# A change to a kernel

A Trainium2 kernel in raw Bass. Each change is traced through the code before it is run; then its result is given, and at the end why.

## The inputs

From the reference program:

~~~python
D_MODEL = 1024
BATCH = 1
SEQ = 512
DEPTH = 1
D_SSM = 512
SSM_GROUP = 16
N_SSM_GROUPS = D_SSM // SSM_GROUP
SSM_STATE = 64
D_ATTN = 512
HEAD_DIM = 64
N_HEADS = D_ATTN // HEAD_DIM
D_MIX = D_SSM + D_ATTN
D_IN = D_SSM + 3 * D_ATTN
MOBA_BLOCK = 256
MOBA_TOPK = 3
Q_CHUNK = 32
N_BUCKETS = 32
MAX_DISTANCE = 128
N_MEM = 256
X_HEADS = 4
X_HEAD_DIM = 128
D_X = X_HEADS * X_HEAD_DIM
D_FF = 2816
CONV_W = 3
EPS = 1e-6
NEG = -1e30
kernel_name = 'hybrid_s5_moba_memxattn_convffn'
~~~

The reference program's inputs, by name, type and shape:

~~~text
x: float32 [1, 512, 1024]
mem: float32 [1, 256, 1024]
norm_mix: float32 [1, 1024]
w_in: float32 [1, 1024, 2048]
attn_qn: float32 [1, 64]
attn_kn: float32 [1, 64]
ssm_lam_re: float32 [1, 32, 64]
ssm_lam_im: float32 [1, 32, 64]
ssm_log_step: float32 [1, 32]
ssm_b_re: float32 [1, 32, 64, 16]
ssm_b_im: float32 [1, 32, 64, 16]
ssm_c_re: float32 [1, 32, 16, 64]
ssm_c_im: float32 [1, 32, 16, 64]
ssm_d: float32 [1, 512]
ssm_w_glu: float32 [1, 512, 512]
ssm_b_glu: float32 [1, 512]
gnorm_ssm: float32 [1, 512]
gnorm_attn: float32 [1, 512]
w_out: float32 [1, 1024, 1024]
rel_bias: float32 [32, 8]
norm_xattn: float32 [1, 1024]
norm_mem: float32 [1, 1024]
x_wq: float32 [1, 1024, 512]
x_wkv: float32 [1, 1024, 1024]
x_wo: float32 [1, 512, 1024]
x_qn: float32 [1, 128]
x_kn: float32 [1, 128]
norm_ffn: float32 [1, 1024]
ffn_w_up: float32 [1, 1024, 5632]
ffn_conv_w: float32 [1, 3, 1, 5632]
ffn_conv_b: float32 [1, 5632]
ffn_w_down: float32 [1, 2816, 1024]
~~~

## The kernel

This version passes the check below. Parts that the changes do not touch are left out, as marked.

~~~python
import math
from contextlib import ExitStack
import numpy as np
import concourse.bass as bass
from concourse import mybir
T = 512
TT = T // 128
D = 1024
KD = D // 128
DS = 512
G, CG, NS = 32, 16, 64
GP = G // 2
H, HD = 8, 64
M = 256
MT = M // 128
XH, XD = 4, 128
# ... lines 17 to 23 left out
QG = 8
NQ = G // QG
# ... lines 26 to 30 left out
COL = {}
_at = 0
for _n, _k in GAINS:
    COL[_n] = _at
    _at += _k
NG = _at
U_SSM, U_Q, U_K, U_V, U_MK, U_MV = 0, 4, 8, 12, 16, 20
U_GLU, U_OUT, U_XQ, U_XO, U_UP, U_DOWN = 24, 26, 34, 38, 42, 86
U_OA = U_OUT + 4
# ... lines 40 to 52 stand in the diff
TURN3 = 2 * math.pi - TURN1 - TURN2
TOP = 3.141592
# ... lines 55 to 68 left out
def layer(nc, A, out):
# ... lines 70 to 76 left out
    with ctx:
        def sb(name, shape, dt=f32):
            return ctx.enter_context(nc.sbuf_tensor(name, shape, dt))
        def sem(name):
            return ctx.enter_context(nc.semaphore(name))
        wring = sb("wring", [128, 4, 2, 1024], f32r)
        xs = sb("xs", [128, 2, KD, T], f32r)
# ... lines 84 to 86 left out
        ones = sb("ones", [128, 1])
        lsrow = sb("lsrow", [GP, 2])
        relb = sb("relb", [NB + 1, H])
        gcol = sb("gcol", [128, NG])
        ccol = sb("ccol", [128, 4, 2 * FT])
        lam = sb("lam", [128, 3 * GP])
        nmix = sb("nmix", [128, KD])
        sp = sb("sp", [128, 24, GP])
# ... lines 95 to 103 stand in the diff
        def region(at, *dims):
            n = int(np.prod(dims))
            v = F[:, at:at + n]
            if len(dims) == 1:
                return v
            names = "abcd"[:len(dims)]
            return v.rearrange(f"p ({' '.join(names)}) -> p {' '.join(names)}",
                               **{k: d for k, d in zip(names, dims)})
        ph = region(0, 2, GP, NC)
        w1 = region(2048, 2, 2, 512)
        bias = region(0, H, 512)
        R0 = 4096
# ... lines 116 to 122 left out
        ptmp = region(R0 + 8960, 2, 576)
        yb = region(R0 + 10112, 512)
        bmat = region(R0 + 10112, 2, GP, CG)
# ... lines 126 to 136 stand in the diff
        uT = region(R1, NQ, T)
        xv = region(R1, MT, 512)
# ... lines 139 to 143 left out
        qk = region(R1 + 2048, TT, 512)
        sg = region(R1 + 2048, 4, 512)
# ... lines 146 to 148 left out
        vrow = region(R1 + 4096, TT, 512)
        mrow = region(R1 + 4096, 2048)
        R2 = R1 + 6144
# ... lines 152 to 160 stand in the diff
        ccol_flat = ccol[:, :, :].rearrange("p a b -> p (a b)")
        pb = [ctx.enter_context(nc.psum_tensor(f"pb{i}", [128, 512], f32)) for i in range(8)]
# ... lines 163 to 170 left out
        t_in = [sem(f"t_in{q}") for q in range(NQ)]
        sy_out = [sem(f"sy_out{q}") for q in range(NQ)]
        y_in = [sem(f"y_in{q}") for q in range(NQ)]
        h_in, gffn_in = sem("h_in"), sem("gffn_in")
# ... lines 175 to 181 stand in the diff
        unit_used = sem("unit_used")
        bank_full = [sem(f"bank_full{i}") for i in range(8)]
        bank_free = [sem(f"bank_free{i}") for i in range(8)]
        act_hi, act_lo = sem("act_hi"), sem("act_lo")
        sq_done = sem("sq_done")
        ms_ready = sem("ms_ready")
        rs_ready, pow_ready = sem("rs_ready"), sem("pow_ready")
        xn_ready = sem("xn_ready")
# ... lines 190 to 196 left out
        mem_ready, zz_ready = sem("mem_ready"), sem("zz_ready")
        gelu_ready, glu_in, hb_ready = sem("gelu_ready"), sem("glu_in"), sem("hb_ready")
# ... lines 199 to 204 stand in the diff
        uses, fills = {}, [0] * 8
        def use(bank, name):
            uses[name] = (bank, fills[bank])
            fills[bank] += 1
        def plan():
# ... lines 210 to 223 left out
            for q in range(NQ):
                use(4, f"w1r{q}"); use(5, f"w1i{q}"); use(6, f"ka{q}"); use(7, f"kb{q}")
                use(4, f"vr{q}"); use(5, f"vi{q}")
                if q > 0:
# ... lines 228 to 240 stand in the diff
            for t in range(TT):
# ... lines 242 to 260 left out
        DONE = {m: f"u{m}" for m in range(4)}
# ... lines 262 to 265 left out
        def wait_unit(eng, u, r=0):
            if u in DONE:
                bank, n = uses[DONE[u]]
                eng.wait_ge(bank_full[bank], r + (n + 1))
            else:
                eng.wait_ge(unit_used, r * 4 + sum(v not in DONE for v in range(u + 1)))
        def fill(pe, name, r=0):
            bank, n = uses[name]
            if n > 0:
                pe.wait_ge(bank_free[bank], r + n)
            return pb[bank]
        def filled(ins, name):
            ins.then_inc(bank_full[uses[name][0]], 1)
        def read(eng, name, r=0):
            bank, n = uses[name]
            eng.wait_ge(bank_full[bank], r + (n + 1))
            return pb[bank]
        def drained(ins, name):
            ins.then_inc(bank_free[uses[name][0]], 1)
# ... lines 285 to 303 stand in the diff
        w_in = A["w_in"][0].rearrange("(k p) n -> p k n", p=128)
# ... lines 305 to 354 left out
        def load_chunk(eng, c, r=0):
# ... lines 356 to 367 left out
        def split_hi(act, u, r=0):
# ... lines 369 to 375 left out
            if g is None:
                ins = nc.scalar.activation(w_unit(u, 0), raw_unit(u), ACT.Copy)
            else:
                for k in range(2):
                    ins = nc.scalar.activation(w_unit(u, 0)[:, k, :], raw_unit(u)[:, k, :], ACT.Copy,
                                               scale=gcol[:, g + k:g + k + 1])
            ins.then_inc(hi_done, 1)
        def split_lo(dve, u, r=0):
            dve.wait_ge(hi_done, r * 4 + (u + 1))
            g = unit_gain(u)
            if g is None:
                ins = nc.vector.tensor_tensor(w_unit(u, 1), raw_unit(u), w_unit(u, 0).bitcast(f32), ALU.subtract)
            else:
                for k in range(2):
                    ins = nc.vector.scalar_tensor_tensor(
                        out=w_unit(u, 1)[:, k, :], in0=raw_unit(u)[:, k, :], scalar=gcol[:, g + k:g + k + 1],
                        in1=w_unit(u, 0)[:, k, :].bitcast(f32), op0=ALU.mult, op1=ALU.subtract)
            ins.then_inc(lo_done, 1)
        def split_next(eng, split, i, j):
            if isinstance(i, int) and i == FT // 2 - 1:
                split(eng, U_DOWN + j)
            else:
                split(eng, U_UP + 4 + j, i)
        def mm3(ps, lh, ll, rh, rl_, first, last):
# ... lines 400 to 407 stand in the diff
        for n, k, _ in EV:
            EVC[n] = at
            at += k
        sq = sb("sq", [128, at])
        ms = sb("ms", [128, at])
        rs = sb("rs", [128, at])
        rt = sb("rt", [128, 2, 32])
# ... lines 415 to 421 stand in the diff
        n_sq = [0]
        def row_square(act, event, t, row):
            if n_sq[0] > 0:
# ... lines 425 to 431 stand in the diff
        @block.sync
        def _(sync):
# ... lines 434 to 448 left out
            sync.dma_start(qk[0:NB + 1, 3, 0:384], A["buckets"]).then_inc(relb_in, 16)
# ... lines 450 to 547 left out
        def _(pool):
            n_step = [0]
            def link(ins):
                n_step[0] += 1
                ins.then_inc(pool_step, 1)
                pool.wait_ge(pool_step, n_step[0])
            def mul(o, a, b):
                return nc.gpsimd.tensor_tensor(o, a, b, ALU.mult)
            def cmul(o_re, o_im, a_re, a_im, b_re, b_im, t1, t2, sign=ALU.add):
                mul(t1, a_re, b_re)
                link(mul(t2, a_im, b_im))
                link(nc.gpsimd.tensor_tensor(o_re, t1, t2, ALU.subtract))
# ... lines 560 to 566 stand in the diff
                .then_inc(ident_ok, 1)
# ... lines 568 to 616 left out
            def pow_event(i):
                name, w, _ = EV[i]
                pool.wait_ge(ms_ready, i + 1)
                nc.gpsimd.tensor_tensor(ev(rs, name), ev(ms, name), mhalf[:, 0:w], ALU.pow).then_inc(pow_ready, 1)
# ... lines 621 to 660 left out
            pool.wait_ge(sq_done, TT)
# ... lines 662 to 669 left out
            w1p_table(3)
# ... lines 671 to 689 stand in the diff
            n_step = [0]
            def link(ins):
                n_step[0] += 1
                ins.then_inc(act_step, 1)
                act.wait_ge(act_step, n_step[0])
            def A_(o, i, f, **k):
                return nc.scalar.activation(o, i, f, **k)
            def inv_root(name):
                act.wait_ge(ms_ready, EVN[name] + 1)
                w = EV[EVN[name]][1]
                link(A_(rt[:, 0, 0:w], ev(ms, name), ACT.Ln))
                A_(ev(rs, name), rt[:, 0, 0:w], ACT.Exp, scale=-0.5).then_inc(rs_ready, 1)
            def x_half_hi(half, ds):
                for d in ds:
                    p = read(act, f"x{'ac'[half]}{d // 2}")
                    A_(xs[:, 0, d, half * 256:half * 256 + 256], p[:, d % 2 * 256:d % 2 * 256 + 256], ACT.Copy,
                       scale=nmix[:, d:d + 1]).then_inc(act_hi, 1)
# ... lines 707 to 732 left out
            for i, name in enumerate(("cr", "cm")):
                p = read(act, name)
                for half in range(2):
                    rows = slice(half * NS, (half + 1) * NS)
                    src = p[rows, :].rearrange("p (a b c) -> p a b c", b=2, c=CG)[:, :, half, :]
                    ins = A_(cmat[rows, i], src, ACT.Copy)
                    if i == 0:
                        ins = A_(cmat[rows, 2], src, ACT.Copy, scale=-1.0)
                drained(ins, name)
            act.wait_ge(mem_in, 16 * MT)
            for t in range(MT):
                row_square(act, "mem", t, memr[:, t, :])
            drained(A_(xbc, read(act, "xb")[:, :], ACT.Copy), "xb")
            split_hi(act, U_Q + 1)
# ... lines 747 to 758 stand in the diff
                drained(A_(dst, src(read(act, name)), ACT.Copy), name)
# ... lines 760 to 770 left out
            def y_out(q):
                if q >= 1:
                    act.wait_ge(sy_out[q - 1], 16)
                for b, n in enumerate("eo"):
                    drained(A_(yb.rearrange("p (a b k) -> p a b k", b=2, k=NC)[:, :, b, :],
                               read(act, f"y{n}{q}")[:, 0:QP * NC].rearrange("p (a k) -> p a k", a=QP), ACT.Copy),
                            f"y{n}{q}")
            def rows(name, dst, tiles=range(TT)):
                for t in tiles:
                    c = EVC["x"] + t
                    p = read(act, f"{name}{t}")
                    ins = A_(dst[:, t, :], p[:, :], ACT.Copy, scale=rs[:, c:c + 1])
                    if name in head_sq:
                        ins = A_(head_sq[name][:, t, :], p[:, :], ACT.Square, scale=rs[:, c:c + 1])
                    drained(ins, f"{name}{t}")
            def m_hi(i):
                p = read(act, f"m{i}")
                for j in range(2):
                    c = COL["norm_mem"] + 2 * i + j
                    A_(bs[:, 0, i * 512 + j * M:i * 512 + (j + 1) * M], p[:, j * M:(j + 1) * M], ACT.Copy,
# ... lines 791 to 799 stand in the diff
                           ACT.Copy, scale=gcol[:, c:c + 1]), f"kt{t}")
# ... lines 801 to 810 left out
            A_(ph[:, 0], turn_at[0], ACT.Sin, scale=-2 * math.pi, bias=quart[:, 0:1]).then_inc(ph_ready, 1)
# ... lines 812 to 822 left out
            weights_in(1)
# ... lines 824 to 830 stand in the diff
                qt_evac(t)
            rows("k", qk, (0, 1))
# ... lines 833 to 859 left out
            def mem_rows(name, dst, t):
                c = EVC["mem"] + t
# ... lines 862 to 879 stand in the diff
            act.wait_ge(mem_ready, 1)
# ... lines 881 to 898 stand in the diff
                    m = GLU_AT.index(s - 2)
                    if m == 0:
                        act.wait_ge(hb_ready, 1)
                    drained(A_(sg[:, m, :], read(act, f"z{m}")[:, :], ACT.Tanh, scale=0.5, bias=hbglu[:, m:m + 1]), f"z{m}")
# ... lines 903 to 906 left out
                if s - 4 in GLU_AT:
                    c = GLU_AT.index(s - 4)
                    act.wait_ge(y2_ready, c + 1)
# ... lines 910 to 918 stand in the diff
            def h_square(name, last_add, event, i, t):
# ... lines 920 to 932 left out
            def qx_rows(t):
                c = EVC["x2"] + t
                drained(A_(qk[:, t, :], read(act, f"qx{t}")[:, :], ACT.Copy, scale=rs[:, c:c + 1]), f"qx{t}")
# ... lines 936 to 1003 left out
        def _(dve):
            n_step, n_hi = [0], [0]
            def link(ins):
                n_step[0] += 1
                ins.then_inc(dve_step, 1)
                dve.wait_ge(dve_step, n_step[0])
            V = nc.vector
            def tt(o, a, b, op):
                return V.tensor_tensor(o, a, b, op)
# ... lines 1013 to 1016 left out
            def lo_of(src, hi, lo, g=1.0):
                n_hi[0] += 1
                dve.wait_ge(act_hi, n_hi[0])
                return stt(lo, src, g, hi.bitcast(f32), ALU.mult, ALU.subtract)
            def mean_sq(name):
                n, eps = EV[EVN[name]][2], 4 * EPS if name == "ss" else EPS
                ts(ev(ms, name), ev(sq, name), 1.0 / n, eps, ALU.mult, ALU.add).then_inc(ms_ready, 1)
            def root(name, ready=None):
# ... lines 1025 to 1027 left out
                else:
                    dve.wait_ge(pow_ready, EVN[name] + (EVN[name] < EVN["q"]))
# ... lines 1030 to 1038 left out
            def head_event(name, src, tiles, heads, pre, last=True):
                for t in tiles:
                    at = t if pre == name else t - tiles[0]
                    after_drain(dve, f"{pre}{t}")
# ... lines 1043 to 1049 stand in the diff
                if last:
                    mean_sq(name)
            def head_rows(name, src, tiles, heads, width):
                root(name)
                for t in tiles:
                    c = EVC[name] + (t - tiles[0]) * heads
                    v = src[:, t, :].rearrange("p (h n) -> p h n", h=heads)
                    tt(v, v, rs[:, c:c + heads].unsqueeze(2).to_broadcast([128, heads, width]), ALU.mult)\
                        .then_inc(xn_ready, 1)
            V.memset(ones[:, :], 1.0).then_inc(ones_ok, 1)
# ... lines 1060 to 1063 left out
            V.memset(relb[NB:NB + 1, :], NEG).then_inc(relb_ok, 1)
            p = read(dve, "nmix")
            drained(V.tensor_copy(nmix[:, :], p[:, 0:KD]), "nmix")
            after_drain(dve, "nmix")
            c = lambda i: sp[:, i, :]
            def x_half_lo(half, ds):
                for d in ds:
# ... lines 1071 to 1074 left out
                    ins = lo_of(p[:, d % 2 * 256:d % 2 * 256 + 256], xs[:, 0, d, at], xs[:, 1, d, at],
# ... lines 1076 to 1236 left out
            V.memset(bias[:, :, 0:256], 0.0).then_inc(far_zero, 1)
# ... lines 1238 to 1242 left out
            def normalise(bank, l0, heads, width, t):
                p = read(dve, bank)
                link(V.reciprocal(rl[:, 0:heads], lsum[:, l0:l0 + heads]))
                drained(tt(yrow[:, t, :].rearrange("p (h n) -> p h n", h=heads),
                           p[:, :].rearrange("p (h n) -> p h n", h=heads),
                           rl[:, 0:heads].unsqueeze(2).to_broadcast([128, heads, width]), ALU.mult), bank)
                after_drain(dve, bank)
# ... lines 1250 to 1258 stand in the diff
            def g_residual(n):
                residual(f"g{n // 2}{n % 2}", n // 2, n % 2, rs[:, EVC["ss"] + n // 2:EVC["ss"] + n // 2 + 1])
            def logits(s):
                h, n = s % H, (s // H + 1) * 128
                p = read(dve, f"sc{s}")
                V.tensor_tensor_reduce(out=p[:, 0:n], in0=p[:, 0:n], in1=bias[:, h, 512 - n:512], scale=-1.0,
                                       scalar=3.0e38, op0=ALU.add, op1=ALU.min,
                                       accum_out=nmx[:, s:s + 1]).then_inc(logit_ready, 1)
            logits(0)
            split_lo(dve, 21)
# ... lines 1269 to 1279 stand in the diff
                    t = s - MK_ROWS_AT
                    head_event("mk", mkrow, [t], XH, "mk", t == MT - 1)
                if s == MK_ROWS_AT + 3:
                    head_rows("mk", mkrow, range(MT), XH, XD)
                if s - 5 in GLU_AT:
                    cc = GLU_AT.index(s - 5)
                    g = gcol[:, COL["gnorm_ssm"] + cc:COL["gnorm_ssm"] + cc + 1]
                    lo_of(yT[:, cc, :], xs[:, 0, cc, :], xs[:, 1, cc, :], g).then_inc(ym_ready, 1)
                if s - 1 in YA_AT:
                    ya_lo(YA_AT.index(s - 1))
                if s - 3 in GLU_AT:
# ... lines 1291 to 1316 stand in the diff
                for half in range(2):
                    at = (slice(4 * half, 4 * half + 4), slice(t * 128, (t + 1) * 128))
# ... lines 1319 to 1322 left out
            for t in range(TT):
# ... lines 1324 to 1328 left out
                if t == TT - 1:
                    split_lo(dve, U_XQ + 1)
# ... lines 1331 to 1337 stand in the diff
            x_lo("x2", TT - 1)
# ... lines 1339 to 1345 left out
            def w_residual(t):
                for half in range(2):
                    if t == 0:
# ... lines 1349 to 1355 stand in the diff
                if t == 0:
                    dve.wait_ge(gffn_in, 16)
                c = EVC[f"x3{t}"]
                stt(x3row[:, t % 2, :], hres[:, t, :], rs[:, c:c + 1], gffn, ALU.mult, ALU.mult).then_inc(xn_ready, 1)
# ... lines 1360 to 1451 left out
        def _(pe):
            def mm(o, l, r, start=True, stop=True):
                return nc.tensor.matmul(o, l, r, start=start, stop=stop)
            def tr(o, i):
                return nc.tensor.transpose(o, i, ident[0:i.shape[0], 0:i.shape[0]])
# ... lines 1457 to 1674 left out
            head_transposes("kt", TT, qk, TT - 1)
# ... lines 1676 to 1700 stand in the diff
            def glu_half(m, half):
                u, at = U_GLU + m // 2, slice(m % 2 * 128, m % 2 * 128 + 128)
# ... lines 1703 to 1721 left out
            def sout_piece(t, i):
                if t == 0:
                    pe.wait_ge(ym_ready, 4 if i >= 2 else 2)
                piece(t, U_OUT + i, i // 2, i % 2, 2, x_tile, lambda t, half: f"g{t}{half}")
            def tile_transposes(name, src):
                p = fill(pe, name)
# ... lines 1728 to 1741 stand in the diff
            for t in range(TT):
                after_drain(pe, f"v{t}")
            for s in range(TT * H):
                if s in MV_AT:
                    mv_tile(MV_AT.index(s))
                for half in range(2):
                    if s - half in GLU_AT:
                        if s == GLU_AT[0]:
                            pe.wait_ge(glu_in, NQ)
                        glu_half(GLU_AT.index(s - half), half)
# ... lines 1752 to 1781 stand in the diff
                piece(t, U_XQ + i, i, 0, 4, x_tile, lambda t, half: f"qx{t}")
# ... lines 1783 to 1787 left out
            def x2_transposes(t):
                after_drain(pe, f"o{t}0")
                after_drain(pe, f"o{t}1")
# ... lines 1791 to 1798 stand in the diff
                    x2_transposes(t - 1)
            def x2_ready(t):
                after_drain(pe, f"x2{t}0")
                after_drain(pe, f"x2{t}1")
# ... lines 1803 to 1808 left out
            def qx_transposes(t):
                pe.wait_ge(xn_ready, NMK + t + 1)
# ... lines 1811 to 1833 left out
            for s in range(TT * XH):
# ... lines 1835 to 1838 left out
                if s < 2 * XH - 2:
                    if s == 2:
                        x2_ready(3)
                    xq_piece((s + 2) // XH + 2, (s + 2) % XH)
                elif s >= 2 * XH:
# ... lines 1844 to 1855 stand in the diff
                if i == 1:
# ... lines 1857 to 1939 left out
~~~

## The check

Each version is built for the chip and then run in the instruction-level simulator with its race detector on. The run must end, and the outputs must be finite and agree with the reference within bounds. A version can fail by a data race, a semaphore race, a deadlock, NaN or inf, wrong values, a read of memory that it has not written, or a refusal by the build. The simulator fills memory that was never written with NaN and refuses most reads of bytes that still belong to an earlier tile. The race detector takes semaphore waits and drains, with what follows from them, as order. Queue order serves between TensorE's matmuls and transposes, except in the row-tile case below; on another engine it does not order a compute instruction's write after an earlier compute instruction's read, whatever the distance. It also counts as data races, when nothing orders them, two engines on one PSUM bank and 32-partition quadrant, reads included; two matmuls from different row tiles of one tiling mode into one bank and quadrant; and two Pool instructions in which different Q7 cores both read or both write the same 16 partitions, the cores being counted from each operand's start partition. A wait on an engine's compute instruction covers its earlier compute instructions. Most reads of SBUF or PSUM bytes last written under another tensor's name are refused, padding included.

## Change 1, to the kernel above

~~~diff
--- before.py
+++ after.py
@@ -40,13 +40,13 @@
 U_END = U_DOWN + FT
 MV_AT = [0, 1, 2, 3, 4, 5, 6, 7]
 GLU_AT = [8, 10, 12, 14]
-SS_AT, MK_ROWS_AT, KX_AT = 20, 24, [29, 30]
-SOUT_AT = [(16, 0, 0), (17, 0, 1), (18, 1, 0), (20, 0, 2), (21, 0, 3), (22, 1, 2), (23, 1, 1), (24, 1, 3), (25, 2, 0),
-           (26, 2, 2), (27, 2, 1), (27, 2, 3), (28, 3, 0), (29, 3, 1), (30, 3, 2), (31, 3, 3)]
-G_ADD_AT = [22, 23, 24, 25, 27, 28, 31]
+SS_AT, MK_ROWS_AT = 20, 2
+SOUT_AT = [(16, 0, 0), (17, 0, 1), (18, 1, 0), (20, 0, 2), (21, 0, 3), (22, 1, 2), (24, 1, 1), (25, 1, 3), (26, 2, 0),
+           (26, 2, 2), (27, 2, 1), (28, 2, 3), (28, 3, 0), (29, 3, 1), (30, 3, 2), (31, 3, 3)]
+G_ADD_AT = [23, 23, 24, 26, 27, 29, 31]
 XO_AT = [4, 5, 6, 8]
 SPLIT_AT = {0: 22, 1: 23, 2: 24, 4: 25, 8: 26, 9: 27, 13: 28, 16: 29, 29: 30, 30: 31, 31: 32}
-YA_AT = [16, 22, 27]
+YA_AT = [20, 22, 27]
 MAGIC = 12582912.0
 TURN1 = 6.28125
 TURN2 = round((2 * math.pi - TURN1) * 2 ** 22) / 2 ** 22
@@ -95,9 +95,9 @@
         pw = sb("pw", [128, 2, GP, L + 1])
         nmx = sb("nmx", [128, 48])
         lsum = sb("lsum", [128, 48])
-        rl = sb("rl", [128, 16])
-        gq = sb("gq", [128, 2])
-        qz_odd = sb("qz_odd", [128, 4, T])
+        rl = sb("rl", [128, TT * H])
+        gq = sb("gq", [128, 1])
+        pbuf = sb("pbuf", [128, 4, T])
         kidx = sb("kidx", [128, NC])
         quart = sb("quart", [128, 1])
         F = sb("F", [128, 4096 + 12416 + 2048 + 2048 + 2048 + 4096])
@@ -126,11 +126,12 @@
         yst = region(R0 + 10624, 512)
         cmat = region(R0 + 11136, 3, GP, CG)
         bb = region(R0 + 11904, 2, GP, CG)
-        pbuf = region(R0, 2, 512)
-        ptb = region(R0 + 1024, 2, 512)
+        ptb = region(R0, 4, 512)
         yrow = region(R0 + 2048, TT, 512)
         mkrow = region(R0 + 4096, MT, 512)
         kxT = region(R0 + 5120, XH, M)
+        yasq = region(R0 + 6144, 4, 128)
+        yasum = region(R0 + 6656, TT, 128)
         hres = region(R0 + 7808, TT, D)
         hff_flat = region(0, FT * T)
         R1 = R0 + 12416
@@ -152,9 +153,8 @@
         w1p = [region(at, 2, 512) for at in (R0 + 2304, R2 + 2048, R2 + 3072, R0 + 2304)]
         turn_at = [region(at, GP, NC) for at in (R0 + 1152, R2)]
         qT = region(R2, 4, T)
-        qz = [qT, qz_odd]
         kT = region(R2 + 2048, 4, T)
-        head_sq = {"q": qz_odd, "k": kT}
+        head_sq = {"q": pbuf, "k": kT}
         xr = region(R2, TT, D)
         cv = region(R2, 4, T)
         memr = mrow.rearrange("p (t d) -> p t d", t=MT)
@@ -175,7 +175,7 @@
         out_done = sem("out_done")
         ident_ok, zero_ok, ones_ok = sem("ident_ok"), sem("zero_ok"), sem("ones_ok")
         half_ok, far_zero = sem("half_ok"), sem("far_zero")
-        gq_zero, gq_ready = sem("gq_zero"), sem("gq_ready")
+        gq_ready = sem("gq_ready")
         step_row, relb_ok = sem("step_row"), sem("relb_ok")
         dve_step, act_step, pool_step = sem("dve_step"), sem("act_step"), sem("pool_step")
         hi_done, lo_done = sem("hi_done"), sem("lo_done")
@@ -199,6 +199,8 @@
         y2_ready, ysq_ready, ysum_ready = sem("y2_ready"), sem("ysq_ready"), sem("ysum_ready")
         ym_ready = sem("ym_ready")
         logit_ready, pv_done = sem("logit_ready"), sem("pv_done")
+        rl_ready, rlrow_ready, ya_ready = sem("rl_ready"), sem("rlrow_ready"), sem("ya_ready")
+        yasq_ready, yasum_ready = sem("yasq_ready"), sem("yasum_ready")
         conv_ready, gate_ready = sem("conv_ready"), sem("gate_ready")
         hff_ready, res_ready = sem("hff_ready"), sem("res_ready")
         XO_BANK, W_BANK = (0, 2, 1, 7), (0, 1, 2, 0, 3, 1, 2, 3)
@@ -228,13 +230,15 @@
                     four(("qt", "m", "kt")[q - 1])
                 use(6, f"ye{q}"); use(7, f"yo{q}")
             for s in range(TT * H):
-                use(3 + s % 2, f"sc{s}"); use(6, f"pt{s}")
+                use(3 + s % 3, f"sc{s}"); use(6, f"pt{s}")
+                if s >= H and s % H == 0:
+                    use(6, f"rl{s // H - 1}")
             for t in range(TT):
                 use(7, f"pv{t}")
+            use(6, "rl3"); use(6, "sa")
             use(0, "mk0"); use(1, "mk1"); use(0, "mv0"); use(1, "mv1")
             use(2, "z0"); use(0, "z1"); use(1, "z2"); use(2, "z3")
-            use(5, "ya0"); use(5, "ss"); use(5, "ya1"); use(5, "ya2"); use(6, "ya3")
-            use(5, "kx0"); use(5, "kx1")
+            use(5, "kx0"); use(3, "kx1")
             for t in range(TT):
                 for half in range(2):
                     use((2 * t + half) % 3, f"g{t}{half}")
@@ -285,19 +289,27 @@
         def after_drain(eng, name, r=0):
             bank, n = uses[name]
             eng.wait_ge(bank_free[bank], r + (n + 1))
-        def wait_values(eng, s, heads, bank, before):
-            if s % heads == heads - 1:
-                read(eng, f"{bank}{s // heads}")
-            else:
-                eng.wait_ge(pv_done, before + s + 1 - s // heads)
+        X_DONE = TT * (H // 2 - 1)
         def pt_evac(eng, copy, s):
-            if s >= 2:
-                wait_values(eng, s - 2, H, "pv", 0)
+            if s >= 4:
+                pair = s // 2 - 2
+                if pair % 4 == 3:
+                    read(eng, f"pv{pair // 4}")
+                else:
+                    eng.wait_ge(pv_done, pair + 1 - pair // 4)
             n = (s // H + 1) * 128
-            drained(copy(ptb[:, s % 2, 0:n], read(eng, f"pt{s}")[:, 0:n]), f"pt{s}")
+            p = read(eng, f"pt{s}")
+            ins = copy(ptb[:, s % 4, 0:n], p[:, 0:n])
+            if s != SS_AT:
+                drained(ins, f"pt{s}")
+            return p
         def xp_evac(eng, copy, s):
             if s >= 2:
-                wait_values(eng, s - 2, XH, "xpv", TT * (H - 1))
+                t, h = (s - 2) // XH, (s - 2) % XH
+                if h == XH - 1:
+                    read(eng, f"xpv{t}")
+                else:
+                    eng.wait_ge(pv_done, X_DONE + s - 1 - t)
             drained(copy(ptb[:, s % 2, 0:M], read(eng, f"xp{s}")[:, 0:M]), f"xp{s}")
         def to_tokens(a):
             return a.rearrange("p (k i) -> p i k", i=L)
@@ -400,8 +412,8 @@
             nc.tensor.matmul(ps, lh, rh, start=first, stop=False)
             nc.tensor.matmul(ps, lh, rl_, start=False, stop=False)
             return nc.tensor.matmul(ps, ll, rh, start=False, stop=last)
-        EV = [("x", TT, D), ("mem", MT, D), ("q", TT * H, HD), ("k", TT * H, HD), ("ss", TT, DS),
-              ("mk", MT * XH, XD), ("ya", TT, DS), ("x2", TT, D)]
+        EV = [("x", TT, D), ("mem", MT, D), ("q", TT * H, HD), ("k", TT * H, HD), ("mk", MT * XH, XD),
+              ("ss", TT, DS), ("ya", TT, DS), ("x2", TT, D)]
         EV += [(f"qx{t}", XH, XD) for t in range(TT)] + [(f"x3{t}", 1, D) for t in range(TT)]
         EVN = {n: i for i, (n, _, _) in enumerate(EV)}
         EVC, at = {}, 0
@@ -415,7 +427,7 @@
         def ev(t, name):
             return t[:, EVC[name]:EVC[name] + EV[EVN[name]][1]]
         junk = qk[:, 0:2, :].rearrange("p a b -> p (a b)")
-        junk_ya, junk_late = region(R0 + 11904, 512), region(R1 + 1024, 1024)
+        junk_late = region(R1 + 1024, 1024)
         sqr_late = region(R0 + 7168, 512)
         mhalf = sb("mhalf", [128, 32])
         hbglu = sb("hbglu", [128, 4])
@@ -425,7 +437,7 @@
                 act.wait_ge(sq_done, n_sq[0])
             n_sq[0] += 1
             c = EVC[event] + t
-            to = {"x": junk, "me": junk, "ya": junk_ya}.get(event[0:2], junk_late)
+            to = {"x": junk, "me": junk}.get(event[0:2], junk_late)
             nc.scalar.activation(to[:, 0:row.shape[1]], row, ACT.Square, accum_out=sq[:, c:c + 1])\
                 .then_inc(sq_done, 1)
         block = ctx.enter_context(nc.Block())
@@ -560,7 +572,6 @@
                 mul(t1, a_re, b_im)
                 link(mul(t2, a_im, b_re))
                 return nc.gpsimd.tensor_tensor(o_im, t1, t2, sign)
-            nc.gpsimd.memset(gq[:, :], 0.0).then_inc(gq_zero, 1)
             link(nc.gpsimd.memset(ident[:, :], 0.0))
             nc.gpsimd.affine_select(out=ident[:, :], in_=ident[:, :], compare_op=ALU.not_equal,
                                     fill=1.0, base=0, pattern=[[-1, 128]], channel_multiplier=1)\
@@ -671,19 +682,42 @@
             ca_table(3)
             pow_event(EVN["k"])
             after_drain(pool, "v3")
-            for q in range(NQ):
+            def glu_input(q):
                 pool.wait_ge(gelu_ready, q + 1)
                 link(nc.gpsimd.tensor_copy(xs[:, 0, 4 + q, :], yT[:, q, :]))
                 nc.gpsimd.tensor_tensor(xs[:, 1, 4 + q, :], yT[:, q, :], xs[:, 0, 4 + q, :].bitcast(f32), ALU.subtract)\
                     .then_inc(glu_in, 1)
-            for i in range(EVN["ss"], len(EV)):
-                name, w, _ = EV[i]
-                if name == "ss":
-                    for n in (1, 2):
-                        pool.wait_ge(ysq_ready, n + 1)
-                        link(nc.gpsimd.tensor_tensor(sg[:, 0, :], sg[:, 0, :], sg[:, n, :], ALU.add))
-                    pool.wait_ge(ysq_ready, 4)
-                    nc.gpsimd.tensor_tensor(sg[:, 0, :], sg[:, 0, :], sg[:, 3, :], ALU.add).then_inc(ysum_ready, 1)
+            def add(o, a, b):
+                return nc.gpsimd.tensor_tensor(o, a, b, ALU.add)
+            for q in range(3):
+                glu_input(q)
+            pow_event(EVN["mk"])
+            glu_input(3)
+            def factor_rows(t):
+                pool.wait_ge(rl_ready, t + 1)
+                nc.gpsimd.tensor_copy(yrow[:, t, :].rearrange("p (h n) -> p h n", h=H),
+                                      rl[:, H * t:H * t + H].unsqueeze(2).to_broadcast([128, H, HD]))                    .then_inc(rlrow_ready, 1)
+            def y_sum(n):
+                pool.wait_ge(ysq_ready, n + 1)
+                return add(sg[:, 0, :], sg[:, 0, :], sg[:, n, :])
+            def attention_sum(t):
+                pool.wait_ge(yasq_ready, t + 1)
+                add(yasum[:, t, :], yasq[:, 0, :], yasq[:, 1, :])
+                link(add(yasq[:, 2, :], yasq[:, 2, :], yasq[:, 3, :]))
+                add(yasum[:, t, :], yasum[:, t, :], yasq[:, 2, :]).then_inc(yasum_ready, 1)
+            factor_rows(0)
+            link(y_sum(1))
+            factor_rows(1)
+            link(y_sum(2))
+            y_sum(3).then_inc(ysum_ready, 1)
+            pow_event(EVN["ss"])
+            attention_sum(0)
+            attention_sum(1)
+            factor_rows(2)
+            attention_sum(2)
+            factor_rows(3)
+            attention_sum(3)
+            for i in range(EVN["ya"], len(EV)):
                 pow_event(i)
         @block.scalar
         def _(act):
@@ -747,12 +781,9 @@
             p = read(act, "par")
             A_(gcol[:, :], p[:, 0:NG], ACT.Copy)
             drained(A_(ccol[:, :, :], p[:, 64:64 + 176].rearrange("p (a b) -> p a b", a=4), ACT.Copy), "par")
-            act.wait_ge(gq_zero, 1)
             after_drain(act, "par")
-            for b in range(2):
-                rows = slice(b * HD, (b + 1) * HD)
-                c = COL["attn_qn"]
-                A_(gq[rows, b:b + 1], gcol[rows, c:c + 1], ACT.Copy, scale=HD ** -0.5).then_inc(gq_ready, 1)
+            c = COL["attn_qn"]
+            A_(gq[:, :], gcol[:, c:c + 1], ACT.Copy, scale=HD ** -0.5).then_inc(gq_ready, 1)
             p = read(act, "relb")
             drained(A_(yst[0:H, 0:384], p[0:H, 0:384], ACT.Copy), "relb")
             def evac(name, dst, src=lambda p: p[:, :]):
@@ -791,9 +822,7 @@
                        scale=gcol[:, c:c + 1]).then_inc(act_hi, 1)
             def qt_evac(t):
                 p = read(act, f"qt{t}")[:, :].rearrange("p (a b) -> p a b", a=4)
-                at = slice(t * 128, (t + 1) * 128)
-                A_(qz[0][:, :, at], p, ACT.Copy, scale=gq[:, 0:1])
-                drained(A_(qz[1][:, :, at], p, ACT.Copy, scale=gq[:, 1:2]), f"qt{t}")
+                drained(A_(qT[:, :, t * 128:(t + 1) * 128], p, ACT.Copy, scale=gq[:, 0:1]), f"qt{t}")
             def kt_evac(t):
                 c = COL["attn_kn"]
                 drained(A_(kT[:, :, t * 128:(t + 1) * 128], read(act, f"kt{t}")[:, :].rearrange("p (a b) -> p a b", a=4),
@@ -824,7 +853,7 @@
             kernels_in(1)
             split_hi(act, 12)
             load_chunk(act, 7)
-            act.wait_ge(gq_ready, 2)
+            act.wait_ge(gq_ready, 1)
             qt_evac(0)
             split_hi(act, 13)
             for t in range(1, TT):
@@ -862,18 +891,28 @@
                 drained(A_(dst[:, t, :], read(act, f"{name}{t}")[:, :], ACT.Copy, scale=rs[:, c:c + 1]), f"{name}{t}")
             def tile_hi(name, dst):
                 A_(dst, read(act, name)[:, :].rearrange("p (a n) -> p a n", a=4), ACT.Copy).then_inc(act_hi, 1)
+            def ya_square(t):
+                act.wait_ge(ym_ready, 4)
+                after_drain(act, f"pv{t}")
+                if t >= 1:
+                    act.wait_ge(yasum_ready, t)
+                A_(yasq[:, :, :].rearrange("p a n -> p (a n)"), yrow[:, t, :], ACT.Square).then_inc(yasq_ready, 1)
             def ya_hi(t):
-                tile_hi(f"ya{t}", xs[:, 0, 4:8, t * 128:(t + 1) * 128])
-            def ya_square(t):
                 after_drain(act, f"pv{t}")
-                row_square(act, "ya", t, yrow[:, t, :])
+                A_(xs[:, 0, 4:8, t * 128:(t + 1) * 128], yrow[:, t, :].rearrange("p (a n) -> p a n", a=4), ACT.Copy)\
+                    .then_inc(act_hi, 1)
+            def factors_in(t):
+                drained(A_(yrow[:, t, :], read(act, f"rl{t}")[:, :], ACT.Copy), f"rl{t}")
+            def kx_in(i):
+                drained(A_(kxT[:, 2 * i:2 * i + 2, :].rearrange("p h m -> p (h m)"), read(act, f"kx{i}")[:, :],
+                           ACT.Copy, scale=gcol[:, COL["x_kn"]:COL["x_kn"] + 1]), f"kx{i}")
             def probabilities(s):
                 n = (s // H + 1) * 128
-                if s >= 2:
-                    read(act, f"pt{s - 2}")
+                if s >= 4:
+                    read(act, f"pt{s - 4}")
                 p = read(act, f"sc{s}")
                 act.wait_ge(logit_ready, s + 1)
-                drained(A_(pbuf[:, s % 2, 0:n], p[:, 0:n], ACT.Exp, scale=-1.0, bias=nmx[:, s:s + 1],
+                drained(A_(pbuf[:, s % 4, 0:n], p[:, 0:n], ACT.Exp, scale=-1.0, bias=nmx[:, s:s + 1],
                            accum_out=lsum[:, s:s + 1]), f"sc{s}")
             probabilities(0)
             y_out(3)
@@ -881,18 +920,16 @@
             for t in range(MT):
                 mem_rows("mk", mkrow, t)
             for s in range(TT * H):
-                if s % 2 == 1:
+                if s % 2 == 1 and s - 1 != SS_AT:
                     pt_evac(act, lambda o, i: A_(o, i, ACT.Copy), s - 1)
                 if s + 1 < TT * H:
                     probabilities(s + 1)
+                if s > H and s % H == 1:
+                    factors_in(s // H - 1)
                 if s in SPLIT_AT:
                     split_hi(act, SPLIT_AT[s])
                 if s == 5:
                     gelu(3)
-                if s - 1 in KX_AT:
-                    i = KX_AT.index(s - 1)
-                    drained(A_(kxT[:, 2 * i:2 * i + 2, :].rearrange("p h m -> p (h m)"), read(act, f"kx{i}")[:, :],
-                               ACT.Copy, scale=gcol[:, COL["x_kn"]:COL["x_kn"] + 1]), f"kx{i}")
                 if s - 2 in MV_AT[6:]:
                     mem_rows("mv", xv, s - 2 - MV_AT[6])
                 if s - 2 in GLU_AT:
@@ -910,9 +947,12 @@
                     g = COL["gnorm_ssm"] + c
                     A_(xs[:, 0, c, :], yT[:, c, :], ACT.Copy, scale=gcol[:, g:g + 1]).then_inc(act_hi, 1)
                     A_(sg[:, c, :], yT[:, c, :], ACT.Square).then_inc(ysq_ready, 1)
-            ya_square(TT - 1)
+            kx_in(0)
+            kx_in(1)
+            factors_in(TT - 1)
             split_hi(act, U_OA + 3)
             ya_hi(TT - 1)
+            ya_square(TT - 1)
             def x_hi(name, t):
                 for half in range(2):
                     tile_hi(f"{name}{t}{half}", xs[:, 0, 4 * half:4 * half + 4, t * 128:(t + 1) * 128])
@@ -1043,7 +1083,7 @@
                     if name in head_sq:
                         sqr = head_sq[name][:, t, :]
                     else:
-                        sqr = sqr_late
+                        sqr = qk[:, 3, :] if name == "mk" else sqr_late
                         link(tt(sqr, src[:, t, :], src[:, t, :], ALU.mult))
                     c = EVC[name] + at * heads
                     link(V.reduce_sum(sq[:, c:c + heads], sqr.rearrange("p (h n) -> p h n", h=heads), AX.X))
@@ -1250,9 +1290,17 @@
             def tile_lo(name, hi, lo, last=True):
                 ins = lo_of(read(dve, name)[:, :].rearrange("p (a n) -> p a n", a=4), hi, lo)
                 drained(ins, name)
+            def ya_scale(t):
+                p = read(dve, f"pv{t}")
+                after_drain(dve, f"rl{t}")
+                drained(tt(yrow[:, t, :], p[:, :], yrow[:, t, :], ALU.mult), f"pv{t}")
             def ya_lo(t):
                 at = slice(t * 128, (t + 1) * 128)
-                tile_lo(f"ya{t}", xs[:, 0, 4:8, at], xs[:, 1, 4:8, at])
+                lo_of(yrow[:, t, :].rearrange("p (a n) -> p a n", a=4), xs[:, 0, 4:8, at], xs[:, 1, 4:8, at])\
+                    .then_inc(ya_ready, 1)
+            def inverse_sums(t):
+                after_drain(dve, f"sc{H * t + H - 1}")
+                V.reciprocal(rl[:, H * t:H * t + H], lsum[:, H * t:H * t + H]).then_inc(rl_ready, 1)
             def residual(name, t, half, factor=1.0):
                 o = hres[:, t, half * 512:(half + 1) * 512]
                 drained(stt(o, read(dve, name)[:, :], factor, o, ALU.mult, ALU.add), name)
@@ -1269,11 +1317,17 @@
             for s in range(TT * H):
                 if s + 1 < TT * H:
                     logits(s + 1)
-                if s in (9, 17, 25):
-                    qd = (s - 9) // 8
-                    normalise(f"pv{qd}", H * qd, H, HD, qd)
+                if s >= H and s % H == 0:
+                    inverse_sums(s // H - 1)
                 if s >= 2 and s % 2 == 0:
                     pt_evac(dve, V.tensor_copy, s - 1)
+                if s == SS_AT + 1:
+                    p = pt_evac(dve, V.tensor_copy, SS_AT)
+                    drained(V.tensor_copy(ev(sq, "ss"), p[:, 384:384 + TT]), f"pt{SS_AT}")
+                    after_drain(dve, f"pt{SS_AT}")
+                    mean_sq("ss")
+                if s > H and s % H == 2:
+                    ya_scale(s // H - 1)
                 if s == 5:
                     skip_in(3)
                 if s in (MK_ROWS_AT, MK_ROWS_AT + 1):
@@ -1291,26 +1345,25 @@
                     m = GLU_AT.index(s - 3)
                     after_drain(dve, f"z{m}")
                     stt(yT[:, m, :], sg[:, m, :], 1.0, yT[:, m, :], ALU.add, ALU.mult).then_inc(y2_ready, 1)
-                if s == SS_AT + 1:
-                    p = read(dve, "ss")
-                    drained(V.tensor_copy(ev(sq, "ss"), p[:, 0:TT]), "ss")
-                    after_drain(dve, "ss")
-                    mean_sq("ss")
-                if s == SS_AT + 2:
+                if s == SS_AT + 3:
                     root("ss")
                     dve.wait_ge(h_in, 16 * TT)
-                if s in G_ADD_AT:
-                    g_residual(G_ADD_AT.index(s))
+                for n, at in enumerate(G_ADD_AT):
+                    if at == s:
+                        g_residual(n)
                 if s - 1 in SPLIT_AT:
                     split_lo(dve, SPLIT_AT[s - 1])
+            inverse_sums(TT - 1)
             pt_evac(dve, V.tensor_copy, TT * H - 1)
-            normalise(f"pv{TT - 1}", H * (TT - 1), H, HD, TT - 1)
             split_lo(dve, U_OA + 2)
+            ya_scale(TT - 1)
             split_lo(dve, U_OA + 3)
             for n in range(len(G_ADD_AT), 2 * TT):
                 g_residual(n)
             ya_lo(TT - 1)
-            dve.wait_ge(sq_done, TT + MT + TT)
+            p = read(dve, "sa")
+            drained(V.tensor_copy(ev(sq, "ya"), p[:, 0:TT]), "sa")
+            after_drain(dve, "sa")
             mean_sq("ya")
             root("ya")
             def x_lo(name, t):
@@ -1331,7 +1384,7 @@
                     split_lo(dve, U_XQ + 2)
                 if t >= 1:
                     x_lo("x2", t - 1)
-            dve.wait_ge(sq_done, TT + MT + TT + TT)
+            dve.wait_ge(sq_done, TT + MT + TT)
             mean_sq("x2")
             split_lo(dve, U_XQ + 3)
             root("x2", x2r_ready)
@@ -1349,7 +1402,7 @@
                         after_drain(dve, f"o{t}{half}")
                     residual(f"w{t}{half}", t, half)
             def x3_mean(t):
-                dve.wait_ge(sq_done, 3 * TT + MT + t + 1)
+                dve.wait_ge(sq_done, 2 * TT + MT + t + 1)
                 mean_sq(f"x3{t}")
             def x3_rows(t):
                 root(f"x3{t}")
@@ -1676,25 +1729,51 @@
             for n in range(1, 4):
                 mk_tile(n)
             def scores(s):
-                qt, h = s // H, s % H
-                p = fill(pe, f"sc{s}")
-                n = (qt + 1) * 128
-                filled(mm(p[:, 0:n], qz[h % 2][:, h // 2, qt * 128:(qt + 1) * 128], kT[:, h // 2, 0:n]), f"sc{s}")
-            def prob_transposes(pre, sc, s, tiles):
+                t, j = s // H, s % H // 2
+                p = [fill(pe, f"sc{s + b}") for b in range(2)]
+                for a in range(t + 1):
+                    for b in range(2):
+                        rows = slice(b * HD, (b + 1) * HD)
+                        last = mm(p[b][:, a * 128:(a + 1) * 128], qT[rows, j, t * 128:(t + 1) * 128],
+                                  kT[rows, j, a * 128:(a + 1) * 128])
+                        if a == t:
+                            filled(last, f"sc{s + b}")
+            def prob_transposes(pre, sc, s, tiles, ring, last_of_fill=True):
                 after_drain(pe, f"{sc}{s}")
                 p = fill(pe, f"{pre}{s}")
                 for a in range(tiles):
-                    last = tr(p[:, a * 128:(a + 1) * 128], pbuf[:, s % 2, a * 128:(a + 1) * 128])
-                filled(last, f"{pre}{s}")
-            def values(s, heads, width, pt, bank, tiles, v):
-                t, h = s // heads, s % heads
-                after_drain(pe, f"{pt}{s}")
-                p = fill(pe, f"{bank}{t}") if h == 0 else pb[uses[f"{bank}{t}"][0]]
-                for a in range(tiles):
-                    last = mm(p[:, h * width:(h + 1) * width], ptb[:, s % 2, a * 128:(a + 1) * 128],
-                              v[:, a, h * width:(h + 1) * width], a == 0, a == tiles - 1)
-                if h == heads - 1:
-                    filled(last, f"{bank}{t}")
+                    last = tr(p[:, a * 128:(a + 1) * 128], pbuf[:, s % ring, a * 128:(a + 1) * 128])
+                if last_of_fill:
+                    filled(last, f"{pre}{s}")
+            def values(s):
+                t, j = s // H, s % H // 2
+                after_drain(pe, f"pt{s}")
+                after_drain(pe, f"pt{s + 1}")
+                p = fill(pe, f"pv{t}") if j == 0 else pb[uses[f"pv{t}"][0]]
+                for a in range(t + 1):
+                    for b in range(2):
+                        at = (s % H + b) * HD
+                        last = mm(p[b * HD:(b + 1) * HD, j * 128:(j + 1) * 128], vrow[:, a, at:at + HD],
+                                  ptb[:, (s + b) % 4, a * 128:(a + 1) * 128], a == 0, a == t)
+                if j == H // 2 - 1:
+                    filled(last, f"pv{t}")
+                else:
+                    last.then_inc(pv_done, 1)
+            def factors(t):
+                pe.wait_ge(rlrow_ready, t + 1)
+                p = fill(pe, f"rl{t}")
+                for j in range(4):
+                    last = tr(p[:, j * 128:(j + 1) * 128], yrow[:, t, j * 128:(j + 1) * 128])
+                filled(last, f"rl{t}")
+            def x_values(s):
+                t, h = s // XH, s % XH
+                after_drain(pe, f"xp{s}")
+                p = fill(pe, f"xpv{t}") if h == 0 else pb[uses[f"xpv{t}"][0]]
+                for a in range(MT):
+                    last = mm(p[:, h * XD:(h + 1) * XD], ptb[:, s % 2, a * 128:(a + 1) * 128],
+                              xv[:, a, h * XD:(h + 1) * XD], a == 0, a == MT - 1)
+                if h == XH - 1:
+                    filled(last, f"xpv{t}")
                 else:
                     last.then_inc(pv_done, 1)
             NMK = 2 * TT + MT
@@ -1728,14 +1807,18 @@
                 for a in range(4):
                     last = tr(p[:, a * 128:(a + 1) * 128], src[:, a * 128:(a + 1) * 128])
                 filled(last, name)
-            def ya_transposes(t):
-                after_drain(pe, f"pv{t}")
-                tile_transposes(f"ya{t}", yrow[:, t, :])
+            def kx_transposes(i):
+                pe.wait_ge(xn_ready, NMK)
+                p = fill(pe, f"kx{i}")
+                for h in range(2):
+                    for t in range(MT):
+                        last = tr(p[:, h * M + t * 128:h * M + (t + 1) * 128],
+                                  mkrow[:, t, (2 * i + h) * XD:(2 * i + h + 1) * XD])
+                filled(last, f"kx{i}")
             for t in range(TT):
                 after_drain(pe, f"qt{t}")
                 after_drain(pe, f"kt{t}")
             scores(0)
-            scores(1)
             for a in range(QP):
                 outputs(3, a)
                 mk_tile(4 + a)
@@ -1752,30 +1835,24 @@
                 for at, t, i in SOUT_AT:
                     if at == s:
                         sout_piece(t, i)
-                prob_transposes("pt", "sc", s, s // H + 1)
-                if s + 2 < TT * H:
+                if s % 2 == 0 and s + 2 < TT * H:
                     scores(s + 2)
-                if s >= 1:
-                    values(s - 1, H, HD, "pt", "pv", (s - 1) // H + 1, vrow)
-                if s in YA_AT:
-                    ya_transposes(YA_AT.index(s))
+                if s > H and s % H == 1:
+                    factors(s // H - 1)
+                if s % 2 == 1 and s >= 3:
+                    values(s - 3)
+                prob_transposes("pt", "sc", s, s // H + 1, 4, s != SS_AT)
                 if s == SS_AT:
                     pe.wait_ge(ones_ok, 1)
                     pe.wait_ge(ysum_ready, 1)
-                    p = fill(pe, "ss")
+                    p = pb[uses[f"pt{s}"][0]]
                     for t in range(TT):
-                        last = mm(p[:, t:t + 1], sg[:, 0, t * 128:(t + 1) * 128], ones[:, 0:1])
-                    filled(last, "ss")
-                if s in KX_AT:
-                    pe.wait_ge(xn_ready, NMK)
-                    i = KX_AT.index(s)
-                    p = fill(pe, f"kx{i}")
-                    for h in range(2):
-                        for t in range(MT):
-                            last = tr(p[:, h * M + t * 128:h * M + (t + 1) * 128],
-                                      mkrow[:, t, (2 * i + h) * XD:(2 * i + h + 1) * XD])
-                    filled(last, f"kx{i}")
-            values(TT * H - 1, H, HD, "pt", "pv", TT, vrow)
+                        last = mm(p[:, 384 + t:385 + t], sg[:, 0, t * 128:(t + 1) * 128], ones[:, 0:1])
+                    filled(last, f"pt{s}")
+            kx_transposes(0)
+            kx_transposes(1)
+            values(TT * H - 2)
+            factors(TT - 1)
             def out_piece(t, i):
                 piece(t, U_OA + i, i // 2, i % 2, 2, lambda part, k, t: x_tile(part, 4 + k, t), lambda t, half: f"o{t}{half}")
             def xq_piece(t, i):
@@ -1791,8 +1868,12 @@
                 h_transposes("x2", t, hres[:, t, :])
             for t in range(TT):
                 if t == 1:
-                    ya_transposes(TT - 1)
-                after_drain(pe, f"ya{t}")
+                    pe.wait_ge(yasum_ready, TT)
+                    p = fill(pe, "sa")
+                    for i in range(TT):
+                        last = mm(p[:, i:i + 1], yasum[:, i, :], ones[:, 0:1])
+                    filled(last, "sa")
+                pe.wait_ge(ya_ready, t + 1)
                 for i in range(4):
                     out_piece(t, i)
                 if t >= 1:
@@ -1844,12 +1925,12 @@
                     if s % XH == 0:
                         after_drain(pe, f"xo{s // XH - 2}")
                     xo_piece(s // XH - 2, s % XH)
-                prob_transposes("xp", "xs", s, MT)
+                prob_transposes("xp", "xs", s, MT, 2)
                 if s >= 1:
-                    values(s - 1, XH, XD, "xp", "xpv", MT, xv)
+                    x_values(s - 1)
                 if s in (6, 10, 14):
                     xo_transposes((s - 6) // 4)
-            values(TT * XH - 1, XH, XD, "xp", "xpv", MT, xv)
+            x_values(TT * XH - 1)
             after_drain(pe, "xo2")
             for i in range(4):
                 xo_piece(2, i)
~~~

### Trace

1. Hunks in order.
 - Schedule constants move: `MK_ROWS_AT` 24→2, `YA_AT[0]` 16→20, `SOUT_AT` and `G_ADD_AT` shift, `KX_AT` goes.
 - `rl` grows to 32 columns, `gq` shrinks to one, `qz_odd` becomes `pbuf` [128,4,T].
 - `ptb` takes R0..R0+2048; `yasq` R0+6144..6656 and `yasum` R0+6656..7168 are new.
 - `gq_zero` goes; `rl_ready`, `rlrow_ready`, `ya_ready`, `yasq_ready`, `yasum_ready` come.
 - Bank plan: `sc` on 3, 4, 5; `rl{t}` and `sa` on 6; `kx0` on 5, `kx1` on 3; `ss` folds into `pt20`.
 - The `pt_evac` and `xp_evac` waits are rewritten. EV puts `mk` before `ss`. `ya` leaves `sq_done`.
 - Pool gains `factor_rows` and `attention_sum`. ACT gains `factors_in`, `kx_in` and a new `ya_square`. DVE gains `ya_scale` and `inverse_sums`.
 - PE: paired `scores` on 64-row tiles, paired `values` on 64-column tiles, `factors`, `sa`.

2. Do the paired scores put two row tiles in one bank? `p = [fill(pe, f"sc{s + b}") for b in range(2)]`: pair 0 uses bank 3 (b=0) and 4 (b=1), pair 2 uses 5 and 3, pair 4 uses 4 and 5. Bank 3 moves from b=0 to b=1 at sc3, but that fill waits for sc0's drain. The Trainium skill's PSUM page forbids different row tiles in one bank at once; the drain wait orders each reuse. The gain in `gq` came from `gcol[rows, c]` for both halves before, so both halves hold it.

3. Do the value matmuls accumulate correctly? For s=8, j=0, t=1: a=0 starts and a=1 adds, on partitions 0:64 for b=0 and 64:128 for b=1. A start clears the bank on written quadrants only, so b=1 leaves b=0's bits alone. Group j=1 starts after j=0 has finished. Output row b*64+d, column j*128+query is the transposed layout, and K is 128, so no row tile arises. Closed.

4. Bank 6 fill order: the plan gives pt8, rl0, pt9, and PE at s=9 runs `factors(0)` before `prob_transposes(9)`. Last come pt31, rl3, sa, matching PE. Bank 5: sc29, kx0. Bank 3: sc30, kx1. Counts agree.

5. Ring waits. `pbuf[s%4]` is rewritten after `read(act, f"pt{s - 4}")`. `ptb[s%4]` at s=20: pair=8, wait `pv_done`≥7; pairs 0..8 give 9-2=7. At s=31: pair 13, wait 11; 14-3=11. At s=10: pair 3, full wait on pv0. Cross s=2: X_DONE=12, wait 13, the first `x_values` increment. All exact.

6. Can the pairs deadlock? PE s issues scores(s+2), needing sc{s-1} and sc{s} drained, which ACT does by its iteration s-1. At s=9, PE fills rl0 after ACT drains pt8; pt9 needs rl0 drained. ACT reaches `factors_in(0)` after probabilities(10), whose sc10 came at PE s=8 and whose logits come at DVE s=9 before any pt9 wait. DVE s=10 runs `ya_scale(0)` after pv0 (PE s=9) and rl0's drain, before PE s=11 fills pv1. No cycle.

7. SS in pt20: n is 384, and the sums land at columns 384..387 of the same bank. ACT skips s-1==20; DVE at s=21 copies `ptb`, copies the sums, then drains once. PE s=21 needs that drain; DVE first does logits(22), filled at PE s=20 before the ysum wait. `ysum_ready` needs ACT s=18 and `rl_ready`≥2 from DVE s=16. Closed.

8. Event order. Indices are x0, mem1, q2, k3, mk4, ss5, ya6. DVE calls mean_sq for mk at s=3 and ss at s=21. Pool runs pow mk after three `glu_input`s, then ss, then ya. DVE s=5 waits for mk's pow; gelu_ready 3 is needed, and gelu(3) alone is printed inside the loop, the earlier calls being left out. `qk[:, 3, :]` as scratch aliases `sg[:,3]`: kt transposes finished before logits(0), and z3's Tanh comes at ACT s=16 behind logit waits on DVE. Closed on printed lines; other tenants of that region before s=3 are left out.

9. Factor path for t=0: DVE s=8 waits for sc7's drain, writes `rl`, increments; Pool writes `yrow[0]`; PE transposes it to bank 6; ACT copies it back; DVE multiplies in place and drains pv0. Each hop waits. Does `ya_lo` read `yrow` on DVE without a wait after DVE's own write? `lo_of` waits for `act_hi`, and `ya_hi` waited for pv{t}'s drain, so the completion comes round through ACT. Closed.

10. `attention_sum`: the linked add covers the first add before `yasum` is read again. ACT rewrites `yasq` only after `yasum_ready`≥t. Where `yT` lies is left out; `act.wait_ge(ym_ready, 4)` follows DVE's last yT read and ACT's Copy of `yT[:, 3]`. All Pool operands start at partition 0.

11. Late Pool chain: PE s=25 `factors(2)` needs `rlrow_ready` 3, after attention_sum(1), hence ya_square(1). Its ACT call is left out. DVE's `ya_lo(1)` stands at s=23. A square placed after `factors_in(2)` at ACT s=25 would close a cycle; no printed line puts it there. yasum_ready 1 needs pow ss from DVE s=21, with no dependence on PE s=25.

12. xs reuse: ya_hi(0) overwrites glu inputs. By ACT s=20, ACT has waited on sc21, filled at PE s=18 after the last glu half at s=15. DVE at s=21 has read sc22. The `act_hi` order is four ym pieces, then ya0..3 on both sides.

13. Residuals: g00 and g01 finish at PE 20 and 21, added at 23; g10 22→24; g11 25→26; g20 26→27; g21 28→29; g30 30→31; g31 after the loop. PE 24 fills bank 0 for g11 after DVE 23 drains g00. Units 26..29 still finish at 28..31, in step with SPLIT_AT 29, 30, 31.

14. Tail: kx fills, then values(30), then factors(3). ACT evacuates kx0, kx1, then rl3, in PE's order. `sa` at t=1 waits for yasum 4 from ya_square(3), which needs only DVE's ya_scale(3). DVE waits for sa before any o drain, and PE issues it after o0's pieces. x2 now waits for TT+MT+TT squares and x3 for 2*TT+MT+t+1, matching the four removed squares.

15. Forecast: each new handoff has a covering wait and each count fits. The riskiest new access is DVE's `ya_lo` read of `yrow`, closed by `dve.wait_ge(act_hi, n_hi[0])` behind `after_drain(act, f"pv{t}")`. The unseen placement of ya_square and the unseen region tenants leave some doubt. A pass is expected.

Verdict before the run: it passes the check (chance of passing: 77 in 100).

### Result

The version passed the check. It also gave the right result on a Trainium2 chip.

## Why change 1 passed

A near version failed with a data race:

~~~text
RaceCondition: Single-core race (core 0)
READ(F) without proper synchronization with prior op WRITE(F) which is Activation instruction #227, but this READ is only synchronized with Activation instructions through #222.
Prior Instruction I-1136 : ACT Activation wait:S[bank_full6]>=53 out=[dt.float32@F_set+7680:[[26752, 128], [1, 512]]] in=[dt.float32@pb6_set:[[512, 128], [1, 512]], 0, 1, 0] func=ActivationFunctionType.Copy  update:S[bank_free6]++1
Current Instruction I-1141 : ACT Activation out=[dt.float32r@xs_set+2432:[[8192, 128], [512, 4], [1, 128]]] in=[dt.float32@F_set+7680:[[26752, 128], [1, 512]], 0, 1, 0] func=ActivationFunctionType.Copy  update:S[act_hi]++1
~~~

From that version to this one:

~~~diff
--- before.py
+++ after.py
@@ -899,4 +899,5 @@
                 A_(yasq[:, :, :].rearrange("p a n -> p (a n)"), yrow[:, t, :], ACT.Square).then_inc(yasq_ready, 1)
             def ya_hi(t):
+                after_drain(act, f"pv{t}")
                 A_(xs[:, 0, 4:8, t * 128:(t + 1) * 128], yrow[:, t, :].rearrange("p (a n) -> p a n", a=4), ACT.Copy)\
                     .then_inc(act_hi, 1)
~~~

The tightest place is the last tile of `yrow`, which holds reciprocal factors first and the scaled attention output afterwards. `factors_in(TT - 1)` writes it on ACT, `ya_scale(TT - 1)` multiplies it in place on DVE, and `ya_hi(TT - 1)` reads it on ACT.

In this version `ya_hi` begins with `after_drain(act, f"pv{t}")`. The pv3 drain is raised by `ya_scale`, which itself ran after `after_drain(dve, f"rl{t}")`. Passing the wait therefore proves that both the ACT write and the DVE multiply have completed.

The near version lacks only that line. Its message names I-1136, the copy from `pb6` into F+7680, and I-1141, the copy from F+7680 into `xs` that raises `act_hi`. With `R0 = 4096`, `yrow[:, 3]` starts at 4096 + 2048 + 1536 = 7680, so these are `factors_in(3)` and `ya_hi(3)`. The read was synchronized only through ACT #222, and the write is #227.

The rule comes from the message and the check's terms: an ACT read of an earlier ACT write needs a wait or an explicit drain, and queue position does not serve as one. DVE's in-place write would likely be unordered with that read too; the message does not name that pair.

The trace in hindsight. The forecast was right. Steps 9 and 15 decided it: they name `after_drain(act, f"pv{t}")` as the guard of the in-place row. They apply it to DVE's `ya_lo` read, while the pair that the near run reports, ACT's `factors_in(3)` write and ACT's `ya_hi(3)` read, is covered only by "Each hop waits".

Step 14 is false in "needs only DVE's ya_scale(3)": `ya_square(3)` also waits for `ym_ready` ≥ 4 and `yasum_ready` ≥ 3. This is harmless.

Steps 8, 10 and 11 rested partly on left-out lines: the other tenants of the `qk` region, the place of `yT`, and the call of `ya_square(1)`. The pass shows that the check met no fault in them.

To carry over. When a buffer is written by one engine, updated in place by a second and read again by the first, check that the first engine's read waits on the second's completion, which must itself follow the first write; the first engine's own queue order does not cover it.
